# A change to a kernel

A Trainium2 kernel in Tile. Each change is traced through the code before it is run; then its result is given, and at the end why.

## The inputs

From the reference program:

~~~python
D_MODEL = 1024
BATCH = 1
SEQ = 1024
DEPTH = 1
N_HEADS = 8
N_KV_GROUPS = 2
GROUP_SIZE = N_HEADS // N_KV_GROUPS
HEAD_DIM = 64
NSA_WIDTH = N_HEADS * HEAD_DIM
KV_WIDTH = N_KV_GROUPS * HEAD_DIM
CMP_STRIDE = 16
CMP_BLOCK = 2 * CMP_STRIDE
CMP_HIDDEN = 256
SEL_BLOCK = 64
SEL_PER_CMP = SEL_BLOCK // CMP_STRIDE
N_SELECT = 16
WINDOW = 512
Q_BLOCK = 128
LRU_WIDTH = 512
LRU_BLOCKS = 8
LRU_BLOCK_DIM = LRU_WIDTH // LRU_BLOCKS
CONV_WIDTH = 4
LRU_C = 8.0
N_BUCKETS = 32
MAX_DISTANCE = 128
N_BRANCHES = 2
EPS = 1e-6
NEG = -1e30
FORCE_SCORE = 1e9
IN_SIZES = (NSA_WIDTH, 6 * KV_WIDTH, NSA_WIDTH, 3 * N_HEADS, LRU_WIDTH, LRU_WIDTH, N_BRANCHES * D_MODEL)
D_IN = NSA_WIDTH + 6 * KV_WIDTH + NSA_WIDTH + 3 * N_HEADS + LRU_WIDTH + LRU_WIDTH + N_BRANCHES * D_MODEL
kernel_name = "hybrid_nsa_rglru_gated_block"
_drawn_inputs = setup_inputs
def setup_inputs(seed: int = 0) -> dict:
    key = jax.random.key(seed)
    ks = jax.random.split(key, 24)
    nrm = lambda k, shape, s: jax.random.normal(k, shape, jnp.float32) * s
    u = jax.random.uniform(ks[17], (LRU_WIDTH,), jnp.float32, 0.9, 0.999)
    sig = u ** (1.0 / LRU_C)
    lru_lambda = jnp.log(sig) - jnp.log1p(-sig)
    return {
        "x": nrm(ks[0], (BATCH, SEQ, D_MODEL), 1.0),
        "norm_gain": 1.0 + nrm(ks[1], (D_MODEL,), 0.1),
        "w_in": nrm(ks[2], (D_MODEL, D_IN), D_MODEL ** -0.5),
        "q_norm_gain": 1.0 + nrm(ks[3], (HEAD_DIM,), 0.1),
        "k_norm_gain": 1.0 + nrm(ks[4], (3, HEAD_DIM), 0.1),
        "cmp_pe": nrm(ks[5], (2, CMP_BLOCK, HEAD_DIM), 0.5),
        "cmp_w1": nrm(ks[6], (2, CMP_BLOCK * HEAD_DIM, CMP_HIDDEN), (CMP_BLOCK * HEAD_DIM) ** -0.5),
        "cmp_b1": nrm(ks[7], (2, CMP_HIDDEN), 0.02),
        "cmp_w2": nrm(ks[8], (2, CMP_HIDDEN, HEAD_DIM), CMP_HIDDEN ** -0.5),
        "rel_bias": nrm(ks[9], (N_BUCKETS, N_HEADS), 0.5),
        "conv_w": nrm(ks[10], (CONV_WIDTH, LRU_WIDTH), CONV_WIDTH ** -0.5),
        "conv_b": nrm(ks[11], (LRU_WIDTH,), 0.02),
        "lru_wa": nrm(ks[12], (LRU_BLOCKS, LRU_BLOCK_DIM, LRU_BLOCK_DIM), LRU_BLOCK_DIM ** -0.5),
        "lru_ba": nrm(ks[13], (LRU_WIDTH,), 0.02),
        "lru_wx": nrm(ks[14], (LRU_BLOCKS, LRU_BLOCK_DIM, LRU_BLOCK_DIM), LRU_BLOCK_DIM ** -0.5),
        "lru_bx": nrm(ks[15], (LRU_WIDTH,), 0.02),
        "lru_lambda": lru_lambda,
        "w_proj_a": nrm(ks[18], (NSA_WIDTH, D_MODEL), NSA_WIDTH ** -0.5),
        "w_proj_b": nrm(ks[19], (LRU_WIDTH, D_MODEL), LRU_WIDTH ** -0.5),
        "w_out": nrm(ks[20], (D_MODEL, D_MODEL), D_MODEL ** -0.5),
    }
def setup_inputs(seed=0):
    import zlib
    import numpy as np
    out = dict(_drawn_inputs(seed))
    spreads = {}
    factors = {'q_norm_gain': 8.0,
     'k_norm_gain': 8.0,
     'cmp_b1': 8.0,
     'rel_bias': 3.438,
     'lru_ba': 64.0,
     'lru_bx': 43.839}
    for name, (base, spread) in spreads.items():
        noise = np.random.default_rng([zlib.crc32(name.encode()), seed]).standard_normal(out[name].shape)
        drawn = base * np.exp(spread * noise) if base else spread * noise
        out[name] = __import__('jax').numpy.asarray(drawn.astype(out[name].dtype))
    for name, factor in factors.items():
        out[name] = (out[name] * factor).astype(out[name].dtype)
    return out
~~~

## The kernel

This version passes the check below. Parts that the changes do not touch are left out, as marked.

~~~python
# ... lines 1 to 5 stand in the diff
from concourse import mybir
from concourse.masks import make_identity
FT = mybir.dt.float32
FR = mybir.dt.float32r
AF = mybir.ActivationFunctionType
OP = mybir.AluOpType
AX = mybir.AxisListType
PSUM = bass.MemoryType.PSUM
DRAM = bass.MemoryType.DRAM
S = 1024
DM = 1024
NT = S // 128
NH = 8
HD = 64
EPS = 1e-6
# ... lines 21 to 27 stand in the diff
NTILE = 9
NEV = 3
EARLY = 12
PB = (4, 2, 1, 2)
QB = ((0, 1, 0, 1, 0), (0, 1, 0, 1, 0))
FB = (0.0,) * 32
BE = 1
SO = (1, 1)
FK = None
F_Q = 4.0
QE = 0x77
# ... lines 39 to 46 stand in the diff
LAT = 14.0
LOOK = 9
F_PREP = 1.3
F_JOB = 1.3
F_LEAD = 4.0
def f(ap):
    return ap.bitcast(FT)
def fr(ap):
    return ap.bitcast(FR)
def build(tc, A, out, dbg=None):
    with ExitStack() as ctx:
        _build(ctx, tc, A, out, dbg)
def _build(ctx, tc, A, out, dbg):
    nc = tc.nc
    dbg = dbg or {}
# ... lines 62 to 67 stand in the diff
        return st, st.enter_context(tc.tile_pool(name=name, bufs=bufs, **kw))
    _, K = pool("const")
# ... lines 70 to 75 stand in the diff
        return ps("ps_s", PB[0])
    def ps_t():
# ... lines 78 to 94 stand in the diff
    def te():
        if tail:
            return next(tail[1])
        return K.tile([128, 512], FT, name="ev", bufs=NEV)
    def te2(tag):
        return K.tile([128, 512], FT, name=tag, bufs={"eo": NEO, "ep": NEP}[tag])
    def t_st():
        return K.tile([128, 512], FT, name="st", bufs=4)
    def t_l(h, k):
        return K.tile([128, 4096], FR, name=("big_l0", "big_l1")[h]).rearrange("p (k n) -> p k n", k=k)
    def p_slc():
        return K.tile([128, 4 * WTOK], FT, name="p_slc", bufs=1)
    def p_win():
        return K.tile([128, 2560], FT, name="p_win", bufs=1)
    def mm3(o, lh, ll, rh, rl, first, last):
        T.matmul(o, lh, rh, start=first, stop=False)
        T.matmul(o, lh, rl, start=False, stop=False)
        T.matmul(o, ll, rh, start=False, stop=last)
    def wload(raw_ap):
        raw = ST.tile([128, WTOK], FT, name="w_raw", bufs=2)[:, :raw_ap.shape[-1]]
        dma(raw, raw_ap)
        return raw
    def wsplit(raw, k, into=None, E=None):
        if into is None:
            into = [ST.tile([128, WTOK], FR, name=n, bufs=2)[:, :raw.shape[-1]] for n in ("w_hi", "w_lo")]
        hi, lo = into
        C.activation(hi, raw, AF.Copy)
        (E or (V if tail else G)).tensor_tensor(out=lo, in0=raw, in1=f(hi), op=OP.subtract)
# ... lines 123 to 133 stand in the diff
    for n_, w in SMALL:
        part[n_] = small[:, c0:c0 + w]
        c0 += w
    gain = part["gain"]
    hT_h = K.tile([128, 8, S], FR, name="big_h")
    hT_l = [t_l(h, 8) for h in range(2)]
    nhalf = K.tile([128, 8], FT, name="nhalf")
    V.memset(nhalf, -0.5)
    ssq = K.tile([128, 8], FT, name="ssq")
    rstd = K.tile([128, 8], FT, name="rstd")
# ... lines 144 to 160 stand in the diff
            for b in range(4):
                T.transpose(pt[:, b * 128:(b + 1) * 128], xs[b][:, kc * 128:(kc + 1) * 128], ident)
            hh = hT_h[:, kc, half * 512:(half + 1) * 512]
# ... lines 164 to 173 stand in the diff
    cbias = K.tile([128, NH, 64], FT, name="cbias")
    bg = K.tile([128, 2, NT, 12], FT, name="bg")
    def chunk_half(o, wh, wl, half):
        t = slice(half * 512, (half + 1) * 512)
        for kc in range(8):
            mm3(o, wh[:, kc], wl[:, kc], hT_h[:, kc, t], hT_l[half][:, kc], kc == 0, kc == 7)
    def chunk(c):
        E = EN[(CE >> c) & 1]
        wh, wl = wsplit(first.pop(0), 8, None, E) if first else wtile(A["w_in"][c], 8, None, E)
        s = []
        for half in range(2):
# ... lines 185 to 191 left out
    for c0 in range(0, NROW, 512):
# ... lines 193 to 199 left out
        V.tensor_tensor(out=neg, in0=o[0:NH, :w], in1=neg, op=OP.add)
        dma(rows_t[:, c0:c0 + w], neg)
    lp = part["lru_p"].rearrange("p (a n) -> p a n", n=4)
    conv_w, conv_b, ba, bx, lam = lp[:, 0:4, :], lp[:, 4, :], lp[:, 5, :], lp[:, 6, :], lp[:, 7, :]
    vw = lambda t: t.rearrange("p (w n e) -> p w n e", w=2, n=4)
    gw_raw = vw(ta())
    gw = K.tile([128, 2, S], FR, name="bias")
    gw_h, gw_l = vw(gw[:, 0]), vw(gw[:, 1])
    G.memset(gw_raw, 0.0)
    for b in range(2):
        r = slice(b * 64, (b + 1) * 64)
# ... lines 211 to 217 stand in the diff
    V.tensor_scalar(out=y[:, 0], in0=lam, scalar1=-1.0, scalar2=None, op0=OP.mult)
    V.tensor_tensor(out=y[:, 1], in0=lam, in1=y[:, 0], op=OP.min)
    C.activation(y[:, 2], y[:, 1], AF.Exp)
    V.tensor_scalar(out=y[:, 3], in0=y[:, 2], scalar1=2.0, scalar2=None, op0=OP.add)
    V.reciprocal(y[:, 3], y[:, 3])
    V.tensor_tensor(out=y[:, 3], in0=y[:, 3], in1=y[:, 2], op=OP.mult)
    V.tensor_tensor(out=y[:, 4], in0=y[:, 3], in1=y[:, 3], op=OP.mult)
    V.memset(y[:, 5], 1.0 / 19)
    for n in (17, 15, 13, 11, 9, 7, 5, 3, 1):
        V.tensor_tensor(out=y[:, 5], in0=y[:, 5], in1=y[:, 4], op=OP.mult)
        V.tensor_scalar(out=y[:, 5], in0=y[:, 5], scalar1=1.0 / n, scalar2=None, op0=OP.add)
    V.tensor_tensor(out=y[:, 5], in0=y[:, 5], in1=y[:, 3], op=OP.mult)
    V.tensor_scalar(out=y[:, 6], in0=y[:, 0], scalar1=0.0, scalar2=0.5, op0=OP.max, op1=OP.mult)
    V.tensor_tensor(out=y[:, 5], in0=y[:, 5], in1=y[:, 6], op=OP.add)
    m4sp = K.tile([128, 4], FT, name="m4sp")
    V.tensor_scalar(out=m4sp, in0=y[:, 5], scalar1=-8.0, scalar2=None, op0=OP.mult)
    yb = DR.tile([4, 128, S], FT, name="yb")
    def lru(n):
        s = chunk(2 * n)
        u = ta()
# ... lines 238 to 251 stand in the diff
        for half in range(2):
            t = slice(half * 512, (half + 1) * 512)
            C.activation(sg[:, t], s[half], AF.Sigmoid)
            V.tensor_tensor(out=sg[:, t], in0=sg[:, t], in1=s[half], op=OP.mult)
        yield
        r = u
        for w, b_, g_ in ((0, ba, r), (1, bx, i)):
            for half in range(2):
                s = ps_t()
                t = slice(half * 512, (half + 1) * 512)
                mm3(s, gw_h[:, w, n], gw_l[:, w, n], uh[:, t], ul[:, t], True, True)
                C.activation(g_[:, t], s, AF.Sigmoid, bias=b_[:, n:n + 1])
        sc = m4sp[:, n:n + 1]
        a, q = ta(), ta()
        C.activation(a, r, AF.Tanh, scale=sc)
        C.activation(q, a, AF.Sqrt, scale=-1.0)
        if LE == 2:
            C.activation(r, a, AF.Copy, scale=-1.0, bias=1.0)
        else:
            EN[LE].tensor_scalar(out=r, in0=a, scalar1=-1.0, scalar2=1.0, op0=OP.mult, op1=OP.add)
        V.reciprocal(r, r)
# ... lines 273 to 281 stand in the diff
        big, dup = p_slc(), p_win()
        kv = [big[:, j * S:(j + 1) * S] for j in range(2)]
        for j in range(2):
            s = chunk(8 + j)
            for half in range(2):
                C.activation(kv[j][:, half * 512:(half + 1) * 512], s[half], AF.Copy)
        yield
        for j in range(2):
# ... lines 290 to 292 left out
            for g in range(2):
                d = dup[:, g * S:(g + 1) * S]
                dma(d[0:64], kv[j][g * 64:(g + 1) * 64])
                dma(d[64:128, 0:S - 1], kv[j][g * 64:(g + 1) * 64, 1:S])
                for b in range(2):
                    dv = d.rearrange("p (c l s) -> p c l s", l=8, s=2)
                    V.tensor_tensor(out=flat[b][:, :, g, 0:63].rearrange("p l c -> p c l"),
                                    in0=dv[:, b:b + 63, :, 0],
# ... lines 301 to 307 stand in the diff
                    yield
                    s = [ps_5(), ps_5()]
            for l in range(16):
                for hf in range(2):
# ... lines 312 to 317 stand in the diff
                C.activation(sg[:, hf], z, AF.Sigmoid, bias=cb1[:, j, hf:hf + 1])
                V.scalar_tensor_tensor(out=hid[:, hf], in0=z, scalar=cb1[:, j, hf:hf + 1], in1=sg[:, hf],
                                       op0=OP.add, op1=OP.mult)
# ... lines 321 to 327 stand in the diff
                kq = hs[0:64, 512:640].rearrange("p (g d) -> p g d", g=2)
# ... lines 329 to 335 stand in the diff
                C.activation(st[:, :, 0], kq[:, :, None, :].to_broadcast([64, 2, 2, 64]), AF.Copy)
                V.tensor_tensor(out=st[:, :, 1], in0=kq[:, :, None, :].to_broadcast([64, 2, 2, 64]),
                                in1=f(st[:, :, 0]), op=OP.subtract)
                pt = ps_t()
                for g in range(2):
                    for hl in range(2):
                        T.transpose(fr(pt[:, (g * 2 + hl) * 64:(g * 2 + hl + 1) * 64]),
# ... lines 343 to 354 stand in the diff
        dma(raw, bass.AP(tensor=rows.tensor, offset=rows.offset + 4 * q * NROW, ap=[[1, 128], [NROW, 4], [1, 256]]))
        V.tensor_copy(bias[:, q * 4:(q + 1) * 4], raw[:, :, ::-1])
    raw = ta()[:, 0:512].rearrange("p (h j) -> p h j", h=8)
    for h in range(NH):
        dma(raw[:, h], bass.AP(tensor=rows.tensor, offset=rows.offset + h * NROW + NF,
# ... lines 360 to 364 left out
    vv = [ta(FR).rearrange("p (t a d) -> p t a d", t=8, a=2) for _ in range(2)]
    qkv1 = DR.tile([NT, 128, 512], FT, name="qkv1")
    def qkv(g):
# ... lines 368 to 380 left out
        for tb in range(NT - 1, -1, -1):
# ... lines 382 to 384 left out
            for kc in range(8):
                wh, wl = ws[kc // 2]
                for j in range(2):
                    c = slice(j * 262, (j + 1) * 262)
                    mm3(o[j][:, 0:262], hT_h[:, kc, t], hT_l[tb // 4][:, kc, tl], wh[:, kc % 2, c], wl[:, kc % 2, c],
                        kc == 0, kc == 7)
# ... lines 391 to 399 stand in the diff
                preps.append(prep(0, tb, e))
                todo.add(tb)
            yield 0.655
        C.activation(bg[:, g], bg[:, g], AF.Tanh, scale=0.5)
        V.tensor_scalar(out=bg[:, g], in0=bg[:, g], scalar1=0.5, scalar2=0.5, op0=OP.mult, op1=OP.add)
    preps = []
    todo = set()
    def prep_stage():
        if preps:
            try:
                next(preps[0])
            except StopIteration:
                preps.pop(0)
    def prep(g, tb, e=None):
        if e is None:
            e = te2("ep")
            dma(e, qkv1[tb])
# ... lines 417 to 429 stand in the diff
        G.tensor_tensor(out=sq[:, 4:6], in0=sq[:, 4:6], in1=kgain[:, 1:3], op=OP.mult)
        yield
        st = K.tile([128, 4, 2, 64], FR, name="st", bufs=4)
        C.activation(st[:, :, 0], sq[:, 0:4], AF.Copy)
        V.tensor_tensor(out=st[:, :, 1], in0=sq[:, 0:4], in1=f(st[:, :, 0]), op=OP.subtract)
        s2 = K.tile([128, 2, 2, 2, 64], FR, name="st", bufs=4)
        y2 = sq[:, 4:6, None, :].to_broadcast([128, 2, 2, 64])
        C.activation(s2[:, :, 0], y2, AF.Copy)
        V.tensor_tensor(out=s2[:, :, 1], in0=y2, in1=f(s2[:, :, 0]), op=OP.subtract)
# ... lines 439 to 443 left out
        pt = ps_t()
# ... lines 445 to 449 left out
        pt = ps_t()
# ... lines 451 to 464 left out
    mb = DR.tile([8, 128, S], FT, name="mb")
    room = {}
    def scores(g, i, br, st):
        b0 = max(0, i - 4) if br else 0
        n = (i + 1 - b0) * 128
        nc_ = 0 if br else 8 * (i + 1)
        lead = 0 if br else 64
        if br and i > 2:
            p, off = p_win(), 0
        else:
            if br == 0 and i > 3:
                room[g] = p_slc()
            p, off = room[g], OFF.get((i, br), 0)
        p = p[:, off:off + 4 * n].rearrange("p (h k) -> p h k", h=4)
# ... lines 479 to 487 stand in the diff
            hh = g * 4 + h
            mx = K.tile([128, 12], FT, name="mx", bufs=6)
            m = 0
            part = []
            for c0, c1 in zip(cuts, cuts[1:]):
                s = ps_s()[:, 0:c1 - c0]
# ... lines 494 to 509 left out
                if br == 1 and i >= 4 and k0 == 0:
                    sv = s[:, 0:128]
                    V.tensor_tensor_reduce(out=sv, in0=sv, in1=w4, scale=1.0, scalar=-3e38, op0=OP.add, op1=OP.max,
                                           accum_out=mx[:, m:m + 1])
# ... lines 514 to 532 left out
            G.tensor_scalar(out=p[:, h], in0=p[:, h], scalar1=mx[:, 9:10],
                            scalar2=bg[:, g, i, 4 * (br + 1) + h:4 * (br + 1) + h + 1], op0=OP.mult, op1=OP.mult)
            if h == 3 and not br:
                V.tensor_scalar(out=mc[:, 1], in0=mc[:, 1], scalar1=1e-30, scalar2=None, op0=OP.max)
                V.reciprocal(mc[:, 2], mc[:, 1])
                V.tensor_tensor(out=mc[:, 2], in0=mc[:, 2], in1=bg[:, g, i, 0:4], op=OP.mult)
# ... lines 539 to 558 stand in the diff
        V.tensor_tensor(out=e, in0=o[64:128], in1=e, op=OP.add)
        dma(yo[4 * g:4 * g + 4, :, i * 128:(i + 1) * 128].rearrange("h d t -> d h t"),
            e.rearrange("d (h t) -> d h t", h=4))
        finished.add((g, i))
        if g == 0:
            preps.append(prep(1, i))
            todo.add(i)
    def units(g):
        for i in range(NT - 1, -1, -1):
            st = {}
            def acc(i=i, st=st):
# ... lines 570 to 583 stand in the diff
                b0 = max(0, i - 4) if br else 0
                def jobs(i=i, br=br, st=st):
                    st[br], js = scores(g, i, br, st)
                    return js
                steps = [lambda kb=kb, b0=b0, br=br, st=st, step=step: step(st[br], kb, b0, br)
                         for kb in range(b0, i + 1)]
                if not br:
# ... lines 591 to 597 stand in the diff
            yt, gt = te(), t_st()
# ... lines 599 to 608 stand in the diff
            dma(bt, mb[m, :, tk])
            wh, wl = pa[m // 2]
            c = slice((m % 2) * 128, (m % 2 + 1) * 128)
            q = 0
            while q < 512:
                s = ps_f(512 - q)
                w = s.shape[-1]
                for kc in range(4):
# ... lines 617 to 635 stand in the diff
        src += [(A["w_pb"][t], 4) for t in range(4)]
        raw = [wload(src[k][0]) for k in range(2)]
        ws = {}
        def more():
            c = len(ws)
            if c < len(src):
# ... lines 642 to 647 left out
        for c, half in order:
            kind, m = seq[c]
# ... lines 650 to 652 left out
            while q < 512:
                o = ps_f(512 - q)
                w = o.shape[-1]
                t = slice(half * 512 + q, half * 512 + q + w)
                tl, eq = slice(q, q + w), e[:, q:q + w]
# ... lines 658 to 669 stand in the diff
                more()
            if (c, half) == (18, 0):
                yt = [t_st() for _ in range(4)]
                for kc in range(4):
                    dma(yt[kc], yb[kc, :, 0:512])
                y2 = ta().rearrange("p (k n) -> p k n", k=2)
# ... lines 676 to 678 left out
        for half in range(2):
            yb2.append(t_l(half, 8))
            if half:
                yt = [y2[:, 0], y2[:, 1], t_st(), t_st()]
# ... lines 683 to 687 left out
        for t4 in range(4):
            wh, wl = ws[20 + t4]
            for half in range(2):
                tk = slice(half * 512, (half + 1) * 512)
                for m in (2 * t4, 2 * t4 + 1):
                    c = slice((m % 2) * 128, (m % 2 + 1) * 128)
                    g_ = te()
                    dma(g_, gb[m, :, tk])
# ... lines 696 to 712 stand in the diff
            into = None if t < 2 else [d2[1][:, 2 * t - 4], d2[1][:, 2 * t - 3]]
# ... lines 714 to 725 stand in the diff
    owed = [0.0]
# ... lines 727 to 737 stand in the diff
            owed[0] -= d
    def attention():
        late = []
        def drain():
            if late:
                late.pop(0)()
# ... lines 744 to 757 left out
        for k, (g, jobs, steps) in enumerate(seq):
# ... lines 759 to 779 left out
            for q, st in enumerate(steps):
# ... lines 781 to 787 left out
                drain()
                late.append(pvk)
                prep_stage()
        drain()
        wo0.extend(out_weights(0))
# ... lines 793 to 809 stand in the diff
        for kp in range(4):
            raw = wload(A["w_out"][nh, kp])
            for k in range(2):
                r = raw[:, k * 512:(k + 1) * 512]
                wh, wl = wo[2 * kp + k]
                C.activation(wh, r, AF.Copy)
# ... lines 816 to 820 left out
    if True:
        for nh in range(2):
            c = slice(nh * 512, (nh + 1) * 512)
            wo = wo0 if nh == 0 else out_weights(1)
            for tb in (4, 5, 6, 7, 0, 1, 2, 3):
                t = slice(tb * 128, (tb + 1) * 128)
                xt = te2(("eo", "ep")[tb % 2]) if tb % 4 < 2 else te()
# ... lines 828 to 830 left out
                for c0 in range(0, 512, w):
                    d = slice(c0, c0 + w)
                    for kc in range(8):
                        mt = mT[tb // 4, kc]
                        th = slice((tb % 4) * 128, (tb % 4 + 1) * 128)
# ... lines 836 to 842 stand in the diff
    d = np.concatenate([np.arange(NF) - 127,
                        (16 * np.arange(NB)[None, :] + np.arange(16)[:, None] - 143).reshape(-1)])
    n = np.maximum(d, 0)
    nf = np.maximum(n, 1).astype(np.float32)
    large = 16 + (np.log(nf / np.float32(16)) / np.float32(np.log(8.0)) * np.float32(16)).astype(np.int32)
# ... lines 848 to 855 left out
def layout(I):
# ... lines 857 to 866 left out
    L = {"x": c(I["x"][0])}
# ... lines 868 to 873 left out
    L["w_tok"] = c(np.array(tok))
    L["gain"] = c(I["norm_gain"].reshape(8, 128).T)
    v4 = lambda a: a.reshape(-1, 4, 128).transpose(2, 0, 1)
    L["lru_p"] = c(np.concatenate([v4(I["conv_w"]), v4(I["conv_b"]), v4(I["lru_ba"]), v4(I["lru_bx"]),
                                   v4(I["lru_lambda"])], axis=1))
# ... lines 879 to 885 stand in the diff
    L["w_pa"], L["w_pb"] = proj(I["w_proj_a"]), proj(I["w_proj_b"])
    L["w_out"] = c(I["w_out"].reshape(4, 2, 128, 2, 512).transpose(3, 0, 2, 1, 4).reshape(2, 4, 128, 1024))
    L["hot"], L["neg"] = _bucket_table()
    L["w4"] = np.where(np.arange(128)[None, :] <= np.arange(128)[:, None], np.float32(NEG), np.float32(0)).astype(np.float32)
    L["rel"] = c(I["rel_bias"])
# ... lines 891 to 894 left out
def kernel(**inputs):
    import concourse.bacc as _bacc
    from concourse.bass_utils import run_bass_kernel_spmd as _run
    L = layout({k: np.asarray(v) for k, v in inputs.items()})
# ... lines 899 to 908 left out
~~~

## The check

Each version is built for the chip and then run in the instruction-level simulator with its race detector on. The run must end, and the outputs must be finite and agree with the reference within bounds. A version can fail by a data race, a semaphore race, a deadlock, NaN or inf, wrong values, a read of memory that it has not written, or a refusal by the build. The simulator fills memory that was never written with NaN and refuses most reads of bytes that still belong to an earlier tile. Tile gives a tile its slot at its first write; tiles of one tag take their slots in the order in which the code first writes them, while other ready work may be reordered; a deadlock over slots is found when the kernel is built.

## Change 1, to the kernel above

~~~diff
--- before.py
+++ after.py
@@ -1,5 +1,5 @@
 import itertools
-from contextlib import ExitStack
+from contextlib import ExitStack, contextmanager
 import numpy as np
 import concourse.bass as bass
 import concourse.tile as tile
@@ -21,7 +21,7 @@
 NEG = -1e30
 NF = 383
 NB = 71
-SMALL = (("gain", 8), ("kgain", 192), ("qgain", 64), ("w4", 128), ("lru_p", 32), ("cw2", 256), ("cb1", 4), ("pe", 32))
+SMALL = (("gain", 8), ("kgain", 192), ("qgain", 64), ("w4", 128), ("lru_p", 32), ("cb1", 4), ("pe", 32))
 NSMALL = sum(w for _, w in SMALL)
 NROW = NF + 16 * NB
 WTOK = 1048
@@ -39,8 +39,24 @@
 RW = 1
 LE = 1
 IE = 0
+ORD = "0c1c0c2c1c323"
+YE = 0
+JE = 15
+UE = 15
+C0 = 0
 CE = 0
 OFF = {(2, 1): 2560, (1, 1): 1536, (1, 0): 2560, (0, 1): 3584}
+NPL = 3
+XW = 5
+PF = 1
+NE = 0
+FW = 256
+LOWP = 0
+KEEPP = 1
+UPE = 0
+DQ = 1
+DO = 0
+NSQ = 2
 NEO = 1
 NEP = 1
 F_MIN = 1.0
@@ -62,6 +78,8 @@
     V, C, G, T = nc.vector, nc.scalar, nc.gpsimd, nc.tensor
     EN = (G, V)
     dma = nc.sync.dma_start
+    def dst(o, i):
+        (dma, nc.gpsimd.dma_start, nc.scalar.dma_start)[DQ if tail else 0](o, i)
     def pool(name, bufs=1, space=None):
         st = ctx.enter_context(ExitStack())
         kw = {"space": space} if space else {}
@@ -70,6 +88,11 @@
     _, ST = pool("stream")
     _, PS = pool("psum", 1, PSUM)
     _, DR = pool("dram", 1, DRAM)
+    @contextmanager
+    def urgent(by):
+        tc.cur_priority -= by
+        yield
+        tc.cur_priority += by
     def ps(name, bufs):
         return PS.tile([128, 512], FT, name=name, bufs=bufs)
     def ps_s():
@@ -78,17 +101,16 @@
         return ps("ps_t", PB[1])
     def ps_o():
         return ps("ps_o", PB[2])
-    halves = []
     def ps_f(most):
         if tail:
             return next(tail[0])()[:, 0:most]
-        if not halves:
-            b = ps("ps_f", 1)
-            halves.append(itertools.cycle([b[:, 0:256], b[:, 256:]]))
-        return next(halves[0])
+        return (ps("ps_f", PF) if PF else ps_s())[:, 0:min(most, FW)]
     def ps_5():
         return next(early)()
-    early = itertools.cycle([ps_s, ps_s, lambda: ps("ps_f", 1), ps_s, ps_s])
+    def rotation():
+        n = PB[0] + PF
+        return itertools.cycle([(lambda: ps("ps_f", PF)) if k * PF // n != (k + 1) * PF // n else ps_s for k in range(n)])
+    early = rotation()
     def ta(dt=FT):
         return K.tile([128, S], dt, name="t", bufs=NTILE)
     tail = []
@@ -123,11 +145,15 @@
         return [x.rearrange("p (k n) -> p k n", k=k) for x in (hi, lo)]
     def wtile(raw_ap, k, into=None, E=None):
         return wsplit(wload(raw_ap), k, into, E)
-    def rsq(o, ss, n, p, w):
-        G.tensor_scalar(out=o, in0=ss, scalar1=1.0 / n, scalar2=EPS, op0=OP.mult, op1=OP.add)
+    def rsq(o, ss, eps, p, w):
+        G.tensor_scalar(out=o, in0=ss, scalar1=1.0, scalar2=eps, op0=OP.mult, op1=OP.add)
         G.tensor_tensor(out=o, in0=o, in1=nhalf[0:p, 0:w], op=OP.pow)
-    ident = K.tile([128, 128], FT, name="ident")
+    ident_r = K.tile([128, 128], FR, name="ident_r")
+    junk = p_win()
+    ident = junk[:, 2 * S:2 * S + 128]
     make_identity(nc, ident)
+    G.tensor_copy(ident_r, ident)
+    ident = f(ident_r)
     small = K.tile([128, NSMALL], FT, name="small")
     part = {}
     c0 = 0
@@ -144,17 +170,19 @@
     xt = [ta() for _ in range(NT)]
     for tb in range(4):
         dma(xt[tb], A["x"][tb * 128:(tb + 1) * 128, :])
+    first = [wload(A["w_in"][0])]
     dma(small, A["small"])
-    first = [wload(A["w_in"][c]) for c in range(2)]
     for tb in range(4, 8):
         dma(xt[tb], A["x"][tb * 128:(tb + 1) * 128, :])
-    junk = p_win()
+        if tb == XW:
+            first.append(wload(A["w_in"][1]))
     for half in range(2):
         xs = xt[half * 4:half * 4 + 4]
         for b in range(4):
             tb = half * 4 + b
-            C.activation(junk[:, (b % 2) * S:(b % 2 + 1) * S], xs[b], AF.Square, accum_out=ssq[:, tb:tb + 1])
-            rsq(rstd[:, tb:tb + 1], ssq[:, tb:tb + 1], DM, 128, 1)
+            C.activation(junk[:, (b % 2) * S:(b % 2 + 1) * S], xs[b], AF.Square, scale=DM ** -0.5,
+                         accum_out=ssq[:, tb:tb + 1])
+            rsq(rstd[:, tb:tb + 1], ssq[:, tb:tb + 1], EPS, 128, 1)
             V.tensor_scalar(out=xs[b], in0=xs[b], scalar1=rstd[:, tb:tb + 1], scalar2=None, op0=OP.mult)
         for kc in range(8):
             pt = (ps_t, ps_t, ps_o)[SO[half] and kc % 3]()
@@ -164,10 +192,9 @@
             C.activation(hh, pt, AF.Copy, scale=gain[:, kc:kc + 1])
             V.scalar_tensor_tensor(out=hT_l[half][:, kc], in0=pt,
                                    scalar=gain[:, kc:kc + 1], in1=f(hh), op0=OP.mult, op1=OP.subtract)
-    ident_r = K.tile([128, 128], FR, name="ident_r")
-    V.tensor_copy(ident_r, ident)
     kcT = K.tile([128, 2, 2, 64], FR, name="kcT")
-    vcc = K.tile([64, 2, 2, 64], FR, name="vcc")
+    vcc = K.tile([128, 2, 2, 64], FR, name="vcc")
+    V.tensor_scalar(out=part["kgain"], in0=part["kgain"], scalar1=HD ** 0.5, scalar2=None, op0=OP.mult)
     kgain = part["kgain"].rearrange("p (b d) -> p b d", b=3)
     gq = part["qgain"]
     w4 = part["w4"]
@@ -211,7 +238,6 @@
         dma(gw_raw[r, :, :, r], A["lru_w"][r])
     C.activation(gw_h, gw_raw, AF.Copy)
     V.tensor_tensor(out=gw_l, in0=gw_raw, in1=f(gw_h), op=OP.subtract)
-    cw2 = part["cw2"].rearrange("p (j h d) -> p j h d", j=2, h=2)
     cb1 = part["cb1"].rearrange("p (j h) -> p j h", j=2)
     pe = part["pe"].rearrange("p (j l) -> p j l", j=2)
     y = K.tile([128, 8, 4], FT, name="spt")
@@ -238,14 +264,17 @@
         for half in range(2):
             C.activation(u[:, half * 512:(half + 1) * 512], s[half], AF.Copy)
         uc = ta()
-        V.tensor_scalar(out=uc, in0=u, scalar1=conv_w[:, 3, n:n + 1],
-                        scalar2=conv_b[:, n:n + 1], op0=OP.mult, op1=OP.add)
+        if C0:
+            C.activation(uc, u, AF.Identity, scale=conv_w[:, 3, n:n + 1], bias=conv_b[:, n:n + 1])
+        else:
+            V.tensor_scalar(out=uc, in0=u, scalar1=conv_w[:, 3, n:n + 1],
+                            scalar2=conv_b[:, n:n + 1], op0=OP.mult, op1=OP.add)
         for k in range(3):
             V.scalar_tensor_tensor(out=uc[:, 3 - k:], in0=u[:, 0:S - 3 + k], scalar=conv_w[:, k, n:n + 1],
                                    in1=uc[:, 3 - k:], op0=OP.mult, op1=OP.add)
         uh, ul = ta(FR), ta(FR)
         C.activation(uh, uc, AF.Copy)
-        V.tensor_tensor(out=ul, in0=uc, in1=f(uh), op=OP.subtract)
+        EN[UE >> n & 1].tensor_tensor(out=ul, in0=uc, in1=f(uh), op=OP.subtract)
         s = chunk(2 * n + 1)
         si = K.tile([128, 2, 64 + S], FT, name="kTs", bufs=1)
         sg, i = si[:, 0, :S], si[:, 1, :S]
@@ -273,9 +302,9 @@
         V.scalar_tensor_tensor(out=a, in0=a, scalar=1.0, in1=r, op0=OP.add, op1=OP.mult)
         V.scalar_tensor_tensor(out=q, in0=q, scalar=2.0, in1=r, op0=OP.mult, op1=OP.mult)
         EN[IE].tensor_tensor(out=i, in0=i, in1=uc, op=OP.mult)
-        V.tensor_tensor(out=i, in0=i, in1=q, op=OP.mult)
+        EN[JE >> n & 1].tensor_tensor(out=i, in0=i, in1=q, op=OP.mult)
         V.tensor_tensor_scan(out=q, data0=a, data1=i, initial=0.0, op0=OP.mult, op1=OP.add)
-        V.tensor_tensor(out=q, in0=q, in1=sg, op=OP.mult)
+        EN[YE >> n & 1].tensor_tensor(out=q, in0=q, in1=sg, op=OP.mult)
         dma(yb[n], q)
         yield
     def compress():
@@ -301,7 +330,7 @@
                                     in1=pe[:, j, None, b * 8:(b + 1) * 8].to_broadcast([128, 63, 8]), op=OP.add)
             w1 = []
             for q in range(8):
-                t = te() if q % 2 else K.tile([128, 512], FT, name=("ph", "pl")[q // 2 % 2], bufs=2)
+                t = te() if q % 2 else K.tile([128, 512], FT, name=("ph", "pl")[q // 2 % 2], bufs=(2, NPL)[q // 2 % 2])
                 w1.append(t.rearrange("p (l n) -> p l n", l=2))
                 dma(w1[q], A["cw1"][:, j, q * 2:(q + 1) * 2])
                 if q == 4:
@@ -312,6 +341,8 @@
                     T.matmul(s[hf][:, 0:128], w1[l // 2][:, l % 2, hf * 128:(hf + 1) * 128],
                              flat[l // 8][:, l % 8], start=(l == 0), stop=(l == 15))
             hs = ta()
+            cw2 = hs[:, 768:896].rearrange("p (h d) -> p h d", h=2)
+            dma(cw2, A["cw2"][j])
             hid, sg = [hs[:, o:o + 256].rearrange("p (h c) -> p h c", h=2) for o in (0, 256)]
             for hf in range(2):
                 z = s[hf][:, 0:128]
@@ -321,7 +352,7 @@
             o = ps_t()
             for g in range(2):
                 for hf in range(2):
-                    T.matmul(o[0:64, g * 64:(g + 1) * 64], hid[:, hf, g * 64:(g + 1) * 64], cw2[:, j, hf],
+                    T.matmul(o[0:64, g * 64:(g + 1) * 64], hid[:, hf, g * 64:(g + 1) * 64], cw2[:, hf],
                              start=(hf == 0), stop=(hf == 1))
             ov = o[0:64, 0:128].rearrange("p (g d) -> p g d", g=2)
             if j == 0:
@@ -329,7 +360,7 @@
                 ss = hs[0:64, 640:642]
                 for g in range(2):
                     C.activation(kq[:, g], ov[:, g], AF.Square, accum_out=ss[:, g:g + 1])
-                rsq(ss, ss, 64, 64, 2)
+                rsq(ss, ss, HD * EPS, 64, 2)
                 V.tensor_tensor(out=kq, in0=ov, in1=ss[:, :, None].to_broadcast([64, 2, 64]), op=OP.mult)
                 V.tensor_tensor(out=kq, in0=kq, in1=kgain[0:64, None, 0, :].to_broadcast([64, 2, 64]), op=OP.mult)
                 st = ta(FR)[0:64, 0:512].rearrange("p (g l a d) -> p g l a d", g=2, l=2, a=2)
@@ -343,12 +374,13 @@
                                     st[:, g, hl].rearrange("p a d -> p (a d)"), ident_r[0:64, 0:64])
                 C.activation(kcT, pt[:, 0:256].rearrange("p (g l c) -> p g l c", g=2, l=2), AF.Copy)
             else:
-                C.activation(vcc[:, :, 0], ov, AF.Copy)
-                V.tensor_tensor(out=vcc[:, :, 1], in0=ov, in1=f(vcc[:, :, 0]), op=OP.subtract)
+                for r in (slice(0, 64), slice(64, 128)):
+                    C.activation(vcc[r, :, 0], ov, AF.Copy)
+                    V.tensor_tensor(out=vcc[r, :, 1], in0=ov, in1=f(vcc[r, :, 0]), op=OP.subtract)
             yield
-    g0, g1, g2, g3, cm = lru(0), lru(1), lru(2), lru(3), compress()
-    for g in (g0, cm, g1, cm, g0, cm, g2, cm, g1, cm, g3, g2, g3):
-        next(g)
+    parts = {"0": lru(0), "1": lru(1), "2": lru(2), "3": lru(3), "c": compress()}
+    for k in ORD:
+        next(parts[k])
     bias = K.tile([128, NH, 256], FT, name="bias")
     for q in range(2):
         raw = ta().rearrange("p (h j) -> p h j", h=4)
@@ -391,9 +423,10 @@
                 if kc < 7:
                     yield 0.655
             e = te()
-            C.activation(e[:, 0:262], o[0][:, 0:262], AF.Copy)
-            C.activation(e[:, 262:512], o[1][:, 0:250], AF.Copy)
-            (V.tensor_copy if BE else C.copy)(bg[:, g, tb], o[1][:, 250:262])
+            with urgent(UPE if g else 0):
+                C.activation(e[:, 0:262], o[0][:, 0:262], AF.Copy)
+                C.activation(e[:, 262:512], o[1][:, 0:250], AF.Copy)
+                (V.tensor_copy if BE else C.copy)(bg[:, g, tb], o[1][:, 250:262])
             if g:
                 dma(qkv1[tb], e)
             else:
@@ -417,13 +450,11 @@
             yield
         tk = slice(tb * 128, (tb + 1) * 128)
         ev = e[:, 0:384].rearrange("p (n d) -> p n d", n=6)
-        sq = K.tile([128, 6, 64], FT, name="sq", bufs=2)
+        sq = K.tile([128, 6, 64], FT, name="sq", bufs=NSQ)
         C.activation(sq, ev, AF.Square)
         ss = K.tile([128, 6], FT, name="ss", bufs=2)
         V.tensor_reduce(out=ss, in_=sq, op=OP.add, axis=AX.X)
-        G.tensor_scalar(out=ss[:, 0:4], in0=ss[:, 0:4], scalar1=1.0, scalar2=HD * EPS, op0=OP.mult, op1=OP.add)
-        G.tensor_scalar(out=ss[:, 4:6], in0=ss[:, 4:6], scalar1=1.0 / HD, scalar2=EPS, op0=OP.mult, op1=OP.add)
-        G.tensor_tensor(out=ss, in0=ss, in1=nhalf[:, 0:6], op=OP.pow)
+        rsq(ss, ss, HD * EPS, 128, 6)
         yield
         V.tensor_tensor(out=sq, in0=ev, in1=ss[:, :, None].to_broadcast([128, 6, 64]), op=OP.mult)
         G.tensor_tensor(out=sq[:, 0:4], in0=sq[:, 0:4], in1=gq[:, None, :].to_broadcast([128, 4, 64]), op=OP.mult)
@@ -479,9 +510,11 @@
         w = lead + n
         cuts = [0, w] if w <= 512 else [0, min(512, w - 256), w] if w <= 1024 else [0, lead, lead + n // 2, w]
         if not br:
-            pc = K.tile([128, 4, 64], FT, name="pc", bufs=2)
+            pc = K.tile([128, 4, 64], FT, name="pc", bufs=1)
             mc = K.tile([128, 4, 4], FT, name="mxc", bufs=2)
-            st["pc"] = [pc[:, h] for h in range(4)]
+            st["pc"] = pc
+            if nc_ < 64:
+                G.memset(pc[:, :, nc_:], 0.0)
             if i == NT - 1:
                 C.activation(kTs[:, :, 0:64], f(kcT[:, g]), AF.Copy)
         def job(h):
@@ -539,20 +572,34 @@
                 G.tensor_tensor(out=pc[:, :, :nc_], in0=pc[:, :, :nc_],
                                 in1=mc[:, 2, :, None].to_broadcast([128, 4, nc_]), op=OP.mult)
         return [p[:, h] for h in range(4)], [lambda h=h: job(h) for h in range(4)]
-    def tr(p, c0, n):
+    def tr(p, c0):
         pt = ps_t()
         for h in range(4):
-            ins = T.transpose(pt[0:n, h * 128:(h + 1) * 128], p[h][:, c0:c0 + n], ident)
+            ins = T.transpose(pt[:, h * 128:(h + 1) * 128], p[h][:, c0:c0 + 128], ident)
         marks.append(ins.ins)
         ph = K.tile([128, 512], FR, name="ph", bufs=2)
-        pl = K.tile([128, 512], FR, name="pl", bufs=2)
-        C.activation(ph[0:n], pt[0:n], AF.Copy)
-        V.tensor_tensor(out=pl[0:n], in0=pt[0:n], in1=f(ph[0:n]), op=OP.subtract)
-        return ph[0:n], pl[0:n]
-    def pv(o, pp, v, first, last):
+        pl = K.tile([128, 512], FR, name="pl", bufs=NPL)
+        C.activation(ph, pt, AF.Copy)
+        V.tensor_tensor(out=pl, in0=pt, in1=f(ph), op=OP.subtract)
+        return ph, pl
+    def tr_c(pc):
+        pt = ps_t()
+        for q in range(2):
+            ins = T.transpose(pt[:, q * 128:(q + 1) * 128], pc[:, 2 * q:2 * q + 2].rearrange("p h c -> p (h c)"), ident)
+        marks.append(ins.ins)
+        ph = K.tile([128, 512], FR, name="ph", bufs=2)
+        pv_ = ph.rearrange("p (q h t) -> p q h t", q=2, h=2)
+        for h in range(2):
+            src = pt[64 * h:64 * h + 64, 0:256].rearrange("p (q t) -> p q t", q=2)
+            C.activation(pv_[0:64, :, h], src, AF.Copy)
+            V.tensor_tensor(out=pv_[64:128, :, h], in0=src, in1=f(pv_[0:64, :, h]), op=OP.subtract)
+        return ph
+    def pv(o, pp, v, first):
         vf = v.rearrange("p a d -> p (a d)")
         T.matmul(o, vf, pp[0], start=first, stop=False)
-        T.matmul(o, vf, pp[1], start=False, stop=last)
+        T.matmul(o, vf, pp[1], start=False, stop=False)
+    def pv_c(o, ph, v):
+        T.matmul(o, v.rearrange("p a d -> p (a d)"), ph, start=False, stop=True)
     def finish(g, i, o):
         e = te2("eo")[0:64]
         C.activation(e, o[0:64], AF.Copy)
@@ -570,14 +617,13 @@
                 if "o" not in st:
                     st["o"] = ps_o()
                 return st["o"]
-            def step(p, kb, b0, br, i=i, acc=acc):
-                pp = tr(p, (kb - b0) * 128, 128)
-                return lambda: pv(acc(), pp, vv[br][:, kb], br == 1 and kb == b0, False)
+            def step(p, kb, b0, br, acc=acc):
+                pp = tr(p, (kb - b0) * 128)
+                return lambda: pv(acc(), pp, vv[br][:, kb], br == 1 and kb == b0)
             def last(i=i, st=st, acc=acc):
-                n = 8 * (i + 1)
-                pp = tr(st["pc"], 0, n)
+                ph = tr_c(st["pc"])
                 def go():
-                    pv(acc(), pp, vcc[0:n, g], False, True)
+                    pv_c(acc(), ph, vcc[:, g])
                     finish(g, i, st["o"])
                 return go
             for br in (1, 0):
@@ -591,7 +637,7 @@
                     steps.append(last)
                 yield jobs, steps
     mT = {}
-    def merge(half, pa, m1, y1):
+    def gated(half, y1):
         tk = slice(half * 512, (half + 1) * 512)
         ya = []
         for kc in range(4):
@@ -599,10 +645,15 @@
             dma(yt, yo[2 * kc:2 * kc + 2, :, tk].rearrange("h d t -> (h d) t"))
             dma(gt, gn[kc, :, tk])
             V.scalar_tensor_tensor(out=yt, in0=yt, scalar=0.5, in1=gt, op0=OP.mult, op1=OP.mult)
+            C.activation(gt, gt, AF.Tanh, scale=0.5)
+            V.scalar_tensor_tensor(out=yt, in0=gt, scalar=1.0, in1=yt, op0=OP.add, op1=OP.mult)
             y2 = y1[:, kc] if y1 is not None else ta(FR)
             C.activation(y2[:, 0:512], yt, AF.Copy)
             V.tensor_tensor(out=y2[:, 512:], in0=yt, in1=f(y2[:, 0:512]), op=OP.subtract)
             ya.append(y2)
+        return ya
+    def merge(half, pa, m1, ya):
+        tk = slice(half * 512, (half + 1) * 512)
         for m in range(8):
             gt, bt = te(), t_st()
             dma(gt, ga[m, :, tk])
@@ -617,19 +668,20 @@
                     mm3(s, wh[:, kc, c], wl[:, kc, c], ya[kc][:, q:q + w], ya[kc][:, 512 + q:512 + q + w],
                         kc == 0, kc == 3)
                     if kc < 3:
-                        yield 0.323
+                        yield w * 0.00126
                 tq = slice(q, q + w)
-                V.scalar_tensor_tensor(out=gt[:, tq], in0=gt[:, tq], scalar=1.0, in1=s, op0=OP.add, op1=OP.mult)
+                with urgent(UPE):
+                    V.scalar_tensor_tensor(out=gt[:, tq], in0=gt[:, tq], scalar=1.0, in1=s, op0=OP.add, op1=OP.mult)
                 q += w
                 if q < 512:
-                    yield 0.323
+                    yield w * 0.00126
             (V if tail else G).tensor_tensor(out=gt, in0=gt, in1=bt, op=OP.add)
             mt = m1[:, m] if m1 is not None else ta(FR)
             C.activation(mt[:, 0:512], gt, AF.Copy, scale=0.5)
             V.scalar_tensor_tensor(out=mt[:, 512:], in0=gt, scalar=0.5, in1=f(mt[:, 0:512]),
                                    op0=OP.mult, op1=OP.subtract)
             mT[half, m] = mt
-            yield 0.323
+            yield w * 0.00126
     def side_work():
         seq = [("b", m) for m in range(8)] + [("n", m) for m in range(4)] + [("a", m) for m in range(8)]
         src = [(A["w_in"][{"b": 10, "n": 18, "a": 22}[k] + m], 8) for k, m in seq]
@@ -658,12 +710,16 @@
                 for kc in range(8):
                     mm3(o, wh[:, kc], wl[:, kc], hT_h[:, kc, t], hT_l[half][:, kc, tl], kc == 0, kc == 7)
                     if kc < 7:
-                        yield 0.323
-                C.activation(eq, o, AF.Tanh, scale=0.5)
-                if kind == "n":
-                    V.scalar_tensor_tensor(out=eq, in0=eq, scalar=1.0, in1=o, op0=OP.add, op1=OP.mult)
+                        yield w * 0.00126
+                with urgent(UPE):
+                    if kind != "n":
+                        C.activation(eq, o, AF.Tanh, scale=0.5)
+                    elif (NE >> m) & 1:
+                        V.tensor_copy(eq, o)
+                    else:
+                        C.activation(eq, o, AF.Copy)
                 q += w
-                yield 0.323
+                yield w * 0.00126
             t = slice(half * 512, (half + 1) * 512)
             dma({"a": ga, "b": gb, "n": gn}[kind][m, :, t], e)
             if half:
@@ -696,17 +752,19 @@
                     q = 0
                     while q < 512:
                         s = ps_f(512 - q)
-                        tq = slice(q, q + s.shape[-1])
+                        w = s.shape[-1]
+                        tq = slice(q, q + w)
                         for kc in range(4):
                             mm3(s, wh[:, kc, c], wl[:, kc, c], yb2[half][:, kc, tq], yb2[half][:, 4 + kc, tq],
                                 kc == 0, kc == 3)
                             if kc < 3:
-                                yield 0.323
-                        V.scalar_tensor_tensor(out=g_[:, tq], in0=g_[:, tq], scalar=1.0, in1=s,
-                                               op0=OP.add, op1=OP.mult)
-                        q += s.shape[-1]
-                        yield 0.323
-                    dma(mb[m, :, tk], g_)
+                                yield w * 0.00126
+                        with urgent(UPE):
+                            V.scalar_tensor_tensor(out=g_[:, tq], in0=g_[:, tq], scalar=1.0, in1=s,
+                                                   op0=OP.add, op1=OP.mult)
+                        q += w
+                        yield w * 0.00126
+                    dst(mb[m, :, tk], g_)
             more()
         d2 = [t_l(0, 4), t_l(1, 4)]
         for t in range(4):
@@ -714,12 +772,13 @@
             pa.append(wtile(A["w_pa"][t], 4, into))
         while (1, 4) not in finished:
             yield 0.0
-        yield from merge(1, pa, K.tile([128, 8, S], FR, name="big_h"), None if tail else d2[0])
+        yield from merge(1, pa, K.tile([128, 8, S], FR, name="big_h"), gated_y.get(1) or gated(1, d2[0]))
     for _ in qkv(0):
         prep_stage()
     qkv1_ = qkv(1)
     next(qkv1_)
     pa = []
+    gated_y = {}
     finished = set()
     marks = []
     side = itertools.chain(qkv1_, side_work())
@@ -727,11 +786,14 @@
     def fill(us):
         owed[0] += us
         while owed[0] > 0:
-            if len(marks) >= LOOK:
+            p0 = tc.cur_priority
+            tc.cur_priority = p0 + LOWP
+            if LOOK and len(marks) >= LOOK:
                 with tc.issue_after(marks[-LOOK]):
                     d = next(side, None)
             else:
                 d = next(side, None)
+            tc.cur_priority = p0 + (tc.cur_priority - p0 - LOWP if KEEPP else 0)
             if not d:
                 owed[0] = 0.0
                 return
@@ -793,17 +855,20 @@
         r1 = K.tile([128, 4, 512], FT, name="bias")
         r2 = K.tile([128, 2, 64 + S], FT, name="kTs", bufs=1)
         ring = [r1[:, k] for k in range(4)] + [r2[:, a, c:c + 512] for a in range(2) for c in (0, 512)]
-        tail.extend([itertools.cycle([ps_s, ps_s, ps_s, ps_s]), itertools.cycle(ring)])
+        tail.extend([itertools.cycle([ps_s] * PB[0]), itertools.cycle(ring)])
+        if not pa:
+            gated_y[1] = gated(1, None)
+        gated_y[0] = gated(0, None)
         for _ in side:
             pass
-        for _ in merge(0, pa, None, None):
+        for _ in merge(0, pa, None, gated_y[0]):
             pass
     def out_weights(nh):
         if nh == 0:
             ws, ww = fr(p_slc()), fr(p_win())
             wo = [(w[:, k * 1024:k * 1024 + 512], w[:, k * 1024 + 512:(k + 1) * 1024])
                   for w, n_ in ((ws, 4), (ww, 2)) for k in range(n_)]
-            wo += [[K.tile([128, 512], FR, name=n_, bufs=2) for n_ in ("ph", "pl")] for _ in range(2)]
+            wo += [[K.tile([128, 512], FR, name=n_, bufs={"ph": 2, "pl": NPL}[n_]) for n_ in ("ph", "pl")] for _ in range(2)]
         else:
             w = [t_l(0, 8), t_l(1, 8)]
             wo = [(w[k // 4][:, k % 4], w[k // 4][:, 4 + k % 4]) for k in range(8)]
@@ -836,7 +901,7 @@
                         tl = slice(512 + (tb % 4) * 128, 512 + (tb % 4 + 1) * 128)
                         mm3(s[:, d], mt[:, th], mt[:, tl], wo[kc][0][:, d], wo[kc][1][:, d], kc == 0, kc == 7)
                     V.tensor_tensor(out=xt[:, d], in0=s[:, d], in1=xt[:, d], op=OP.add)
-                    dma(out[t, nh * 512 + c0:nh * 512 + c0 + w], xt[:, d])
+                    (dma, nc.gpsimd.dma_start, nc.scalar.dma_start)[DO](out[t, nh * 512 + c0:nh * 512 + c0 + w], xt[:, d])
     if "yo" in dbg:
         dma(dbg["yo"], yo)
 def _bucket_table():
@@ -879,7 +944,7 @@
     bd = lambda a: a.reshape(4, 2, 64, 64).transpose(1, 2, 0, 3).reshape(128, 4, 64)
     L["lru_w"] = c(np.stack([bd(I["lru_wa"]), bd(I["lru_wx"])], axis=1))
     L["cw1"] = c(I["cmp_w1"].reshape(2, 16, 128, 256).transpose(2, 0, 1, 3))
-    L["cw2"] = c(I["cmp_w2"].reshape(2, 2, 128, 64).transpose(2, 0, 1, 3))
+    L["cw2"] = c(I["cmp_w2"].reshape(2, 2, 128, 64).transpose(0, 2, 1, 3))
     L["cb1"] = c(I["cmp_b1"].reshape(2, 2, 128).transpose(2, 0, 1))
     L["pe"] = c(I["cmp_pe"].reshape(2, 16, 2, 64).transpose(2, 3, 0, 1).reshape(128, 2, 16))
     proj = lambda a: c(a.reshape(4, 128, 4, 256).transpose(2, 1, 0, 3).reshape(4, 128, 1024))
~~~

### Trace

1. Hunks in order.
 - Imports: `contextmanager`. `SMALL` loses `("cw2", 256)`.
 - New constants. `ORD` is spelled out; `NPL = 3`, `PF = 1`, `FW = 256`, `DQ = 1`; `UPE`, `LOWP` and `NE` are 0.
 - `dst`, `urgent`, `ps_f` and `rotation` are new or rewritten: DMA queue, priority, PSUM tag `ps_f`.
 - `rsq` takes its eps. `ident` moves into `junk` (tag `p_win`) and then becomes a view of `ident_r`.
 - Load order of `first`; Square gets a scale; `vcc` has 128 rows; `kgain` is scaled in place.
 - LRU engine choices; `pl` bufs; `cw2` goes by DMA into `hs[:, 768:896]`.
 - `prep` uses one `rsq`. `pc` bufs 2 to 1, with a memset. `tr_c` and `pv_c` are new.
 - `merge` is split into `gated` and `merge`; the "n" gate is stored raw; tail order changes; the layout of `cw2` changes.

2. Identity. `make_identity` writes `junk[:, 2048:2176]`; `G.tensor_copy(ident_r, ident)` reads it; `ident = f(ident_r)` serves later transposes. The Squares write `junk[:, 0:2048]` only, so no overlap. Does `dup = p_win()` overwrite the identity? By then nothing reads it from `junk`, and the old tile's release covers the copy. The values 0 and 1 survive float32r. Closed by `G.tensor_copy(ident_r, ident)`.

3. Norm algebra. Square with `scale=DM ** -0.5` sums x²/1024, so `rsq(..., EPS, 128, 1)` gives the same rstd. For the k's, (sum + 64·EPS)^-0.5 is rstd/8, and `kgain` is multiplied by `HD ** 0.5` = 8 before `compress` and `prep` read it. The q columns already used 1.0 and `HD * EPS`. `nhalf` is [128, 8], and the widths used are 1, 2 and 6. The printed consumers all agree.

4. `cw2`. The layout transpose (0,2,1,3) gives [2,128,2,64], so `A["cw2"][j]` is [128,2,64], matching `cw2 = hs[:, 768:896]` viewed as (2,64). Inside `hs`: hid 0:256, sg 256:512, kq 512:640, ss 640:642, cw2 768:896; disjoint. Is the tile's first-write order disturbed? The DMA is now the first write of `hs`, but no other `ta()` stands between `hs = ta()` and the old first write. How `A` is filled is in left-out lines; with the name gone from `SMALL` there is no printed conflict.

5. Space, in bytes per partition: `small` −1024, `pc` −1024, `ident` −512, `pl` +2048; `vcc` keeps its free bytes. Net −512. All printed `pl` sites give 3: compress by `(2, NPL)[q // 2 % 2]` (q = 2, 6), `tr`, and `out_weights`. PSUM: 4+2+1 tiles plus `ps_f` 1 is 8 banks.

6. PSUM rotation. With PF=1 and n=5, `k*1//5 != (k+1)*1//5` only at k=4: [s,s,s,s,f]. `ps_f` now makes a tile per piece of 256. Could two `ps_f` tiles be open at once with one buffer? In side work each is filled (kc 0..7), evicted, then the next is made; likewise in the w_pb loop and `merge`. So each release is traced before the next allocation. Widths: `w = o.shape[-1]` is 256, twice; in the tail 512, once. The yields of `w * 0.00126` are positive, so `if not d` does not stop early at them. The line with which `qkv` takes its tiles is left out and not altered.

7. Priorities. `urgent(0)` changes nothing, and `LOWP=0, KEEPP=1` writes back the current value. Only the existence of `tc.cur_priority` matters; no printed line shows it.

8. `vcc`. For r = 64:128, `C.activation(vcc[r, :, 0], ov)` reads PSUM partitions 0–63 and writes 64–127. The VectorE subtract has one PSUM input at 0 and one SBUF input at 64, so the rule of the Trainium skill's VectorE page about two SBUF inputs in different quadrants does not apply. `finish` already mixes `o[64:128]` with `e` at 0. Both start partitions are quadrant starts.

9. `tr_c`. For q=0 the transpose of `pc[:, 0:2]` puts head h, block c at partition 64h+c, columns 0:128; q=1 puts heads 2, 3 at columns 128:256. `src` for h=1 is partitions 64:128; `pv_[0:64, :, 1]` covers head columns 1 and 3. The low parts land at 64:128 with the same columns. All 128×512 of `ph` is written. `pv_c` contracts 128 rows: hi·v plus lo·v, with `v` duplicated; output rows 0–63 use v hi and 64–127 v lo, as before. `start=False, stop=True` closes the group once.

10. Unwritten columns of `pc`? For i=0, nc_=8, `G.memset(pc[:, :, 8:], 0.0)`; for i=3, 32:; for i=7 nc_=64, no memset. The columns below nc_ are those the old transpose read. `vcc` rows up to 63 were already read at i=7, so they are finite. Whether a left-out line of `job` writes beyond nc_ is not shown; the printed multiply stops at `:nc_`.

11. `pc` with one buffer. Could the memset of unit i−1 need a slot whose reader is traced later? `units` yields br=1 then br=0, so between two `pc` tiles stands a whole window unit. For i>3 `p_slc`, also one buffer, has the same renewal, and `last` follows its reads directly. A memset that waits does not bar other ready work, and `tr_c` of the old tile needs nothing from the new `pc`. No cycle seen.

12. Gate "n". Stored now: o. `gated`: yt = 0.5·y·o, gt = tanh(0.5·o), yt = (gt+1)·yt, which equals the old product. The in-place tanh follows the read of `gt`; a tracked hazard.

13. Tail. `gated(0, None)` runs before the rest of `side`. Does it read `gn` before the "n" chunks wrote it? They are c = 8..11 of 20. Side totals by its yields: qkv1 about 42 µs, gates about 207, w_pb 41, merge 41; the n's end near 42 + 124 if the left-out `order` is near sequential. Attention has 148 steps and 128 jobs, with printed factors of 1.3, so the n's should be well past. `while (1, 4) not in finished` also shows side waiting for attention. The fill lines are left out, so this stays probable.

14. Slots of `t` in the tail (9). If `pa` is empty: 4+4, plus possibly `y2`, is 9. Then `merge(1)` writes into `big_h` and releases four. `merge(0)` holds 4 `ya` and wants 8 `mt`: 12 over 9. Does mt 5 deadlock? It waits for `ya`, whose last readers are the m=7 matmuls. Those need only `ps_s` tiles, freed by adds into the eight-entry ring. Side's tail work ends before `merge(0)`, so it does not enter. If `pa` is not empty, `gated(1, d2[0])` uses a big_l0 tile, free once yb2 is done.

15. Engines. `YE=0` puts `q*sg` on GpSimd, all operands SBUF. `dst` uses a GpSimd DMA in the tail, float32 to float32 in DRAM, no PSUM; Tile tracks `mb` before `dma(bt, mb[...])`. `first` is popped in the order appended.

16. Weighing. No certain fault was found. The riskiest new access is `gated(0, None)` reading `gn` before side is drained, closed only by the estimate in step 13; next is `tr_c` reading all 64 columns of `pc`, closed by `G.memset(pc[:, :, nc_:], 0.0)`. A slot deadlock in the tail is the likeliest failure if one comes. The forecast is a pass.

Verdict before the run: it passes the check (chance of passing: 79 in 100).

### Result

The version passed the check.

## Why change 1 passed

A near version was refused by the build:

~~~text
ValueError: Not enough space for pool "psum" with 18 kb per partition, max_allocated=0 in MemoryType.PSUM. There was 8 banks left
  Pool allocated at kernel.py:79
  line 959, in kernel: build(tc, args, out)
  line 66, in build: with ExitStack() as ctx:
~~~

From that version to this one (the hunks that bear on the fault; 17 others are left out):

~~~diff
--- before.py
+++ after.py
@@ -40,9 +40,16 @@
 LE = 1
 IE = 0
+ORD = "0c1c0c2c1c323"
+YE = 0
+JE = 15
+UE = 15
+C0 = 0
 CE = 0
 OFF = {(2, 1): 2560, (1, 1): 1536, (1, 0): 2560, (0, 1): 3584}
 NPL = 3
-PF = 2
-FW = 512
+XW = 5
+PF = 1
+NE = 0
+FW = 256
 LOWP = 0
 KEEPP = 1
@@ -98,10 +105,10 @@
         if tail:
             return next(tail[0])()[:, 0:most]
-        return ps("ps_f", PF)[:, 0:min(most, FW)]
+        return (ps("ps_f", PF) if PF else ps_s())[:, 0:min(most, FW)]
     def ps_5():
         return next(early)()
     def rotation():
         n = PB[0] + PF
-        return itertools.cycle([(lambda: ps_f(512)) if k * PF // n != (k + 1) * PF // n else ps_s for k in range(n)])
+        return itertools.cycle([(lambda: ps("ps_f", PF)) if k * PF // n != (k + 1) * PF // n else ps_s for k in range(n)])
     early = rotation()
     def ta(dt=FT):
~~~

The change brings in `PF = 1` and makes the fourth PSUM tag's buffer count depend on it. The psum pool must hold every tag at its full count, each tile `[128, 512]` in FT being one 2 KiB bank. With `PB = (4, 2, 1, 2)`, `ps_s` takes `PB[0]` = 4, `ps_t` takes `PB[1]` = 2, `ps_o` takes `PB[2]` = 1, and `ps("ps_f", PF)` takes 1. That is 8 banks, or 16 KiB per partition, exactly the size that the Trainium skill's PSUM page gives, so no slack remains.

The near version had `PF = 2`. Nine banks are 18 KiB, which is the message's "18 kb per partition" against "8 banks left". The build refused the pool, so nothing was run. `FW = 512` against 256 cannot account for it: the tile is allocated at its full 512 columns either way, and `min(most, FW)` only slices it. The limit of 8 banks comes from the message and from that PSUM page. The other differing lines shown add no PSUM tag.

With one buffer, `ps_f` still works because each printed side piece finishes its matmuls and is evicted before the next `ps_f` tile is requested.

On a chip. No chip run of this version is shown, and a pass in the simulator leaves that open.

The trace in hindsight. Step 5 decided it, with "4+2+1 tiles plus `ps_f` 1 is 8 banks"; step 6 closed the reuse of that one buffer. Step 13 is false in "merge 41": one merge half gives 8 m × 2 pieces × 4 yields = 64 yields of 0.32256, about 20.6. Its other sums hold to rounding (the gates come to 206.4).

Steps 13 and 14 rested on left-out lines: `order` and the `fill` calls. The pass settles that `gn` was written before `gated(0, None)` read it, that the tail's `t` slots do not deadlock in this build, and that `tc.cur_priority` exists. Step 16 named the `gn` read as the riskiest access, while the bank count, full to the last bank, is where the near version broke.

To carry over. When a change makes a PSUM tag's `bufs` a constant, sum the banks of all tags in the pool against 8; narrowing a slice such as `FW` frees no bank.
